# Re-pacing the attention phase: logit row placement for the fifth tile, timing of the last gate projection's evacuation, and spreading of output-projection and selection steps

A Trainium2 kernel in raw Bass, reviewed for correctness before it was run.

## The reference

~~~python
import jax, jax.numpy as jnp
from jax import lax
import numpy as np
D_MODEL = 1024
BATCH = 1
SEQ = 1024
DEPTH = 1
CHUNK = 64
D_MIX = D_MODEL
A_WIDTH = 512
A_GROUPS = 4
A_GROUP_DIM = A_WIDTH // A_GROUPS
A_BLOCK = 128
B_HEADS = 8
B_HEAD_DIM = 64
B_WIDTH = B_HEADS * B_HEAD_DIM
B_KV_DIM = B_HEAD_DIM
IDX_HEADS = 8
IDX_DIM = 64
TOPK_MAX = 256
Q_BLOCK = 128
NORM_EPS = 1e-6
NEG = -1e30
IN_SIZES = (A_WIDTH, A_WIDTH, A_WIDTH,
            B_WIDTH, B_KV_DIM, B_KV_DIM, B_WIDTH,
            IDX_HEADS * IDX_DIM, IDX_DIM, IDX_HEADS)
D_IN = 3272
kernel_name = "hybrid_sgu_dsa_chunk_causal_block"
def rmsnorm(x, g):
    x32 = x.astype(jnp.float32)
    y = x32 * lax.rsqrt(jnp.mean(x32 * x32, axis=-1, keepdims=True) + NORM_EPS)
    return (y * g.astype(jnp.float32)).astype(x.dtype)
def layernorm(x, g):
    x32 = x.astype(jnp.float32)
    mu = jnp.mean(x32, axis=-1, keepdims=True)
    var = jnp.mean(jnp.square(x32 - mu), axis=-1, keepdims=True)
    y = (x32 - mu) * lax.rsqrt(var + NORM_EPS)
    return (y * g.astype(jnp.float32)).astype(x.dtype)
def split_cols(h, sizes):
    outs, off = [], 0
    for s in sizes:
        outs.append(h[..., off:off + s])
        off += s
    return outs
def spatial_gating(u, v, v_gain, w_s, b_s):
    bsz, seq, _ = u.shape
    nb = seq // A_BLOCK
    u = jax.nn.gelu(u)
    v = jax.nn.gelu(v).reshape(bsz, nb, A_BLOCK, A_GROUPS, A_GROUP_DIM)
    v = layernorm(v, v_gain.reshape(A_GROUPS, A_GROUP_DIM))
    pos = jnp.arange(A_BLOCK)
    mask = (pos[None, :] // CHUNK) <= (pos[:, None] // CHUNK)
    w = jnp.where(mask[None], w_s, jnp.zeros_like(w_s))
    s = jnp.einsum('gij,bnjgc->bnigc', w, v) + b_s.T[None, None, :, :, None]
    return u * s.reshape(bsz, seq, A_WIDTH)
def sparse_attention(q, k, v, qi, ki, wi):
    bsz, seq = q.shape[:2]
    topk = min(TOPK_MAX, seq // 4)
    nb = seq // Q_BLOCK
    key_chunk = jnp.arange(seq) // CHUNK
    slopes = 2.0 ** (-8.0 * jnp.arange(1, B_HEADS + 1, dtype=jnp.float32) / B_HEADS)
    scale = B_HEAD_DIM ** -0.5
    ki32 = ki.astype(jnp.float32)
    gather = jax.vmap(lambda a, i: a[i])
    def to_blocks(a):
        return a.reshape(bsz, nb, Q_BLOCK, *a.shape[2:]).swapaxes(0, 1)
    def block(args):
        qb, qib, wib, qpos = args
        logits = jnp.einsum('bqhd,bsd->bqhs', qib.astype(jnp.float32), ki32)
        idx_score = jnp.einsum('bqhs,bqh->bqs', jax.nn.relu(logits), wib.astype(jnp.float32))
        qchunk = qpos // CHUNK
        admissible = key_chunk[None, :] <= qchunk[:, None]
        idx_score = jnp.where(admissible[None], idx_score, NEG)
        _, sel = lax.top_k(idx_score, topk)
        valid = (sel // CHUNK) <= qchunk[None, :, None]
        k_sel = gather(k, sel)
        v_sel = gather(v, sel)
        scores = jnp.einsum('bqhd,bqkd->bhqk', qb, k_sel).astype(jnp.float32) * scale
        dist = jnp.abs(qpos[None, :, None] - sel).astype(jnp.float32)
        scores = scores - slopes[None, :, None, None] * dist[:, None]
        scores = jnp.where(valid[:, None], scores, NEG)
        p = jax.nn.softmax(scores, axis=-1).astype(v.dtype)
        return jnp.einsum('bhqk,bqkd->bqhd', p, v_sel)
    qpos_blocks = jnp.arange(seq).reshape(nb, Q_BLOCK)
    out = lax.map(block, (to_blocks(q), to_blocks(qi), to_blocks(wi), qpos_blocks))
    return out.swapaxes(0, 1).reshape(bsz, seq, B_HEADS * B_KV_DIM)
def setup_inputs(seed: int = 0) -> dict:
    key = jax.random.key(seed)
    ks = jax.random.split(key, 11)
    f32 = jnp.float32
    return {
        "x": jax.random.normal(ks[0], (BATCH, SEQ, D_MODEL), f32),
        "norm_gain": 1.0 + 0.02 * jax.random.normal(ks[1], (DEPTH, D_MODEL), f32),
        "w_in": jax.random.normal(ks[2], (DEPTH, D_MODEL, D_IN), f32) * D_MODEL ** -0.5,
        "sgu_norm_gain": 1.0 + 0.02 * jax.random.normal(ks[3], (DEPTH, A_WIDTH), f32),
        "sgu_w": jax.random.normal(ks[4], (DEPTH, A_GROUPS, A_BLOCK, A_BLOCK), f32) * A_BLOCK ** -0.5,
        "sgu_b": 1.0 + 0.1 * jax.random.normal(ks[5], (DEPTH, A_GROUPS, A_BLOCK), f32),
        "q_norm_gain": 1.0 + 0.02 * jax.random.normal(ks[6], (DEPTH, B_HEAD_DIM), f32),
        "k_norm_gain": 1.0 + 0.02 * jax.random.normal(ks[7], (DEPTH, B_HEAD_DIM), f32),
        "idx_k_norm_gain": 1.0 + 0.02 * jax.random.normal(ks[8], (DEPTH, IDX_DIM), f32),
        "branch_norm_gain": 1.0 + 0.02 * jax.random.normal(ks[9], (DEPTH, D_MIX), f32),
        "w_out": jax.random.normal(ks[10], (DEPTH, D_MIX, D_MODEL), f32) * D_MIX ** -0.5,
    }
def reference(x, norm_gain, w_in, sgu_norm_gain, sgu_w, sgu_b, q_norm_gain, k_norm_gain,
              idx_k_norm_gain, branch_norm_gain, w_out):
    bsz, seq, _ = x.shape
    idx_w_scale = (IDX_HEADS ** -0.5) * (IDX_DIM ** -0.5)
    for l in range(DEPTH):
        h = rmsnorm(x, norm_gain[l])
        proj = jnp.einsum('bsd,de->bse', h, w_in[l])
        a_u, a_v, a_z, b_q, b_k, b_v, b_z, i_q, i_k, i_w = split_cols(proj, IN_SIZES)
        ya = spatial_gating(a_u, a_v, sgu_norm_gain[l], sgu_w[l], sgu_b[l])
        q = rmsnorm(b_q.reshape(bsz, seq, B_HEADS, B_HEAD_DIM), q_norm_gain[l])
        k = rmsnorm(b_k, k_norm_gain[l])
        qi = i_q.reshape(bsz, seq, IDX_HEADS, IDX_DIM)
        ki = layernorm(i_k, idx_k_norm_gain[l])
        wi = i_w * idx_w_scale
        yb = sparse_attention(q, k, b_v, qi, ki, wi)
        ga = branch_norm_gain[l, :A_WIDTH].reshape(A_GROUPS, A_GROUP_DIM)
        gb = branch_norm_gain[l, A_WIDTH:].reshape(B_HEADS, B_KV_DIM)
        oa = rmsnorm(ya.reshape(bsz, seq, A_GROUPS, A_GROUP_DIM), ga).reshape(bsz, seq, A_WIDTH)
        ob = rmsnorm(yb.reshape(bsz, seq, B_HEADS, B_KV_DIM), gb).reshape(bsz, seq, B_WIDTH)
        mixed = jnp.concatenate([oa * jax.nn.silu(a_z), ob * jax.nn.silu(b_z)], axis=-1)
        x = x + jnp.einsum('bse,ed->bsd', mixed, w_out[l])
    return x
_drawn_inputs = setup_inputs
def setup_inputs(seed=0):
    import zlib
    import numpy as np
    out = dict(_drawn_inputs(seed))
    spreads = {}
    factors = {'sgu_norm_gain': 8.0,
     'sgu_b': 2.994,
     'q_norm_gain': 8.0,
     'k_norm_gain': 8.0,
     'branch_norm_gain': 5.554}
    for name, (base, spread) in spreads.items():
        noise = np.random.default_rng([zlib.crc32(name.encode()), seed]).standard_normal(out[name].shape)
        drawn = base * np.exp(spread * noise) if base else spread * noise
        out[name] = __import__('jax').numpy.asarray(drawn.astype(out[name].dtype))
    for name, factor in factors.items():
        out[name] = (out[name] * factor).astype(out[name].dtype)
    return out
~~~

## The kernel before

This version passed the check below.

Parts that the change does not touch are left out, as marked.

~~~python
import itertools
from contextlib import ExitStack
import concourse.bass as bass
from concourse import mybir
F32 = mybir.dt.float32
F32R = mybir.dt.float32r
F16 = mybir.dt.float16
BF16 = mybir.dt.bfloat16
I32 = mybir.dt.int32
I8 = mybir.dt.int8
ALU = mybir.AluOpType
ACT = mybir.ActivationFunctionType
AX = mybir.AxisListType
P = 128
HALF = 64
BANK = 512
TOPK = 256
NEG = -1e30
EPS = 1e-6
BIG = 3.0e38
def hybrid_block(nc, x, norm_gain, w_in, sgu_norm_gain, sgu_w, sgu_b, q_norm_gain, k_norm_gain,
                 idx_k_norm_gain, branch_norm_gain, w_out, out):
    _, S, D = x.shape
    T = S // P
    KB = D // P
    G = sgu_w.shape[1]
    H = 8
    DH = q_norm_gain.shape[1]
    A_W = G * P
    B_W = H * DH
    T0 = TOPK // P
    IDX_SCALE = (H ** -0.5) * (DH ** -0.5)
# ... lines 33 to 38 left out
    NKV = 2 * DH
    NIK = DH + H
# ... lines 41 to 45 left out
    UNITS = unit(BZ, T - 1) + 1
    def keys(t):
        return P * (t + 1)
    WARM_0, WARM_1 = 14, 14
    IN_HALVES = 2
    ROUNDS_FROM = 2
    IQ_W_BEHIND = 1
    SPLIT = 5
    sc_off = {t: sum(keys(s) for s in range(T0, t)) for t in range(T0, T)}
    SC_COLS = sum(keys(t) for t in range(T0, T))
    ctx = ExitStack()
    with ctx:
        def psum(name, shape):
            return ctx.enter_context(nc.psum_tensor(name, shape, F32))
        def sem(name):
            return ctx.enter_context(nc.semaphore(name))
# ... lines 62 to 75 left out
        NSTAGE = 3
# ... lines 77 to 89 left out
        EARLY = 2
        FREE = 4
        TANH_FROM = 3
        PT_AT = (2, 3, 5, 6)
# ... lines 94 to 173 left out
        CONSTS = 16 * 9
# ... lines 175 to 183 left out
        q_dram = nc.dram_tensor("q_scratch", (S, B_W), F32, kind="Internal").ap()
        z_dram = nc.dram_tensor("z_scratch", (S, B_W), F32, kind="Internal").ap()
# ... lines 186 to 250 left out
        q_lo_done = sem("q_lo_done")
        s_done = sem("s_done")
        max_done = sem("max_done")
        exp_done = sem("exp_done")
# ... lines 255 to 288 left out
        Q_AT, MIX_AT, YT_AT = 4, 0, (6, 2)
        HALF_THEN_Q = (2, 3)
# ... lines 291 to 298 left out
                if h == MIX_AT and t > 1:
                    tp_plan += [("m", t - 2, 0), ("m", t - 2, 1)]
                if h == Q_AT and t + 1 < T:
                    tp_plan.append(("q", t + 1))
                tp_plan += [("p", t, h, g) for g in range(1 + (t >= 4))]
        tp_plan += [("m", T - 2, 0), ("m", T - 2, 1), ("y", T - 1, 1), ("m", T - 1, 0), ("m", T - 1, 1)]
        tp_wide = range(tp_plan.index(("q", 0)), tp_plan.index(("p", 3, 4, 0)) + 1)
        tp_slot = {}
        for n, key in enumerate(tp_plan):
            if n == 0 or n == tp_wide.stop:
                turn = itertools.cycle(range(2))
            elif n == tp_wide.start:
                turn = itertools.cycle((n % 2, 1 - n % 2, 2))
            tp_slot[key] = next(turn)
        third_users = [key for key in tp_plan if tp_slot[key] == 2]
        STEPS_BZ = [3] + [2] * 14 + [1]
        assert sum(STEPS_BZ) == KB * (T - FREE)
        last_units = {}
        for m in range(len(STEPS_BZ)):
            for n in range(sum(STEPS_BZ[:m]), sum(STEPS_BZ[:m + 1])):
                if n % KB == KB - 1:
                    last_units[m] = FREE + n // KB
        FIRST_HALF_W_AT = {2: FREE, 5: FREE + 1, 9: FREE + 2, 13: FREE + 3}
        W_AT = (16, 16, 17, 17, 18, 21, 21, 22)
        BY_POOL = 5
        def pv_bank(n):
            return ps_lg[1][:, BANK:2 * BANK] if n < 2 * EARLY else ps_pv[:, :]
        def x_part(t):
            return t + min(t, IN_HALVES)
        def x_blocks(t):
            return (slice(0, 4), slice(4, KB)) if t < IN_HALVES else (slice(0, KB),)
        def head_no(t, h):
            return H * t + h
        groups_before = {t: H * t + H * max(0, t - 4) for t in range(T + 1)}
        def last_group(m):
            t, h = divmod(m, H)
            return t, h, int(t >= 4)
        def group_no(t, h, g):
            return groups_before[t] + h * (1 + (t >= 4)) + g
        def tp_release(key):
            kind = key[0]
            if kind == "k":
                return k_lo_done, key[1] + 1
            if kind == "w":
                return sguT_copied, 1
            if kind == "qi":
                return qi_lo_done, 2 * (key[1] - T0) + 2
            if kind == "sgu":
                return gate_ready, key[1] + 1
            if kind == "q":
                return q_lo_done, 2 * key[1] + 2
            if kind == "m":
                return m_lo_done, 2 * key[1] + key[2] + 1
# ... lines 352 to 365 left out
        def _(sp):
# ... lines 367 to 371 left out
            def load_w(c, k):
# ... lines 373 to 376 left out
                if c < O1:
                    src = w_in[0, P * k:P * (k + 1), chunk_src[c]:chunk_src[c] + BANK]
                else:
                    src = w_out[0, P * k:P * (k + 1), BANK * (c - O1):BANK * (c - O1 + 1)]
                sp.dma_start(stage[:, n % NSTAGE, :], src).then_inc(stage_loaded[n % NSTAGE], 16)
            def rows(t):
# ... lines 383 to 411 left out
            def store_z(t):
                sp.wait_ge(proj_evac, unit(BZ, t) + 1)
                sp.dma_start(z_dram[P * t:P * (t + 1), :],
                             nat[:, unit(BZ, t) % 2, :]).then_inc(z_stored[t % 2], 16)
# ... lines 416 to 465 left out
            def store_out(t):
                sp.wait_ge(out_ready, 2 * (t + 1))
                sp.dma_start(out[0, rows(t), :].rearrange("p (k c) -> p k c", c=P),
                             res[t]).then_inc(out_stored, 16)
            sp.wait_ge(proj_done, UNITS)
            load_res(0)
            for i in range(2):
# ... lines 473 to 490 left out
        def _(pool):
# ... lines 492 to 508 left out
            def k_rows(t):
                rows = kvi[:, t % 2, :]
                pool.wait_ge(proj_evac, unit(KVI, t) + 1)
                pool.tensor_copy(v_hl[:, t, 0:DH], rows[:, DH:NKV]).then_inc(kvi_used, 1)
                pool.tensor_scalar(idx_w[:, t, :], rows[:, NKV + DH:N0], IDX_SCALE, 1.0,
# ... lines 514 to 546 left out
            def au(t):
                pool.wait_ge(proj_evac, unit(AU, t) + 1)
                pool.wait_ge(gate_ready, t + 1)
                pool.tensor_tensor(y_a[:, t, :], y_a[:, t, :], nat[:, unit(AU, t) % 2, :],
# ... lines 551 to 561 left out
            def mix_a(t):
                pool.wait_ge(proj_evac, unit(AZ, t) + 1)
                pool.wait_ge(ya_normed, t + 1)
                pool.tensor_tensor(y_a[:, t, :], y_a[:, t, :], nat[:, unit(AZ, t) % 2, :],
# ... lines 566 to 627 left out
        def _(act):
# ... lines 629 to 660 left out
            def hi_x(t):
                for i, ks in enumerate(x_blocks(t)):
                    act.wait_ge(xT_done, x_part(t) + i + 1)
                    act.copy(xT_hi[:, ks, P * t:P * (t + 1)],
                             ps_lg[t % 2][:, :].rearrange("p (k s) -> p k s", k=KB)[:, ks, :]).then_inc(x_hi_done, 1)
            def evac_kvi(t):
                u = unit(KVI, t)
# ... lines 668 to 672 left out
                act.activation(kvi[:, t % 2, :], ps_proj[u % 2][:, 0:N0], ACT.Copy,
                               scale=rstd_x[:, t:t + 1]).then_inc(proj_evac, 1)
            def hi_k(t):
                act.wait_ge(kT_done, t + 1)
                if t == 0:
                    act.wait_ge(consts_loaded, CONSTS)
                slot = ps_tp[tp_slot[("k", t)]]
                act.activation(k_hh[:, P * t:P * (t + 1)], slot[:, 0:P], ACT.Copy,
                               scale=gk[:, 0:1]).then_inc(k_hi_done, 1)
                act.activation(ki_hh[:, P * t:P * (t + 1)], slot[:, P:2 * P], ACT.Copy,
                               scale=gik[:, 0:1]).then_inc(k_hi_done, 1)
            hi_x(0)
# ... lines 685 to 715 left out
            def evac(c, t):
# ... lines 717 to 729 left out
                act.activation(nat[:, u % 2, :], ps_proj[u % 2][:, :], func[c],
                               scale=rstd_x[:, t:t + 1]).then_inc(proj_evac, 1)
            def tanh_z(t):
                u = unit(BZ, t)
                act.wait_ge(proj_done, u + 1)
                act.wait_ge(half_rstd_ready, 1)
                act.wait_ge(z_stored[t % 2], 16 * (t // 2))
                act.activation(nat[:, u % 2, :], ps_proj[u % 2][:, :], ACT.Tanh,
                               scale=half_rstd[:, t:t + 1]).then_inc(z_tanh, 1)
            def hi_qi(t):
                if t >= T0 + 2:
                    act.wait_ge(logits_done, H * (t - T0 - 1))
                act.wait_ge(qiT_done, t - T0 + 1)
                for odd in range(2):
                    bank = ps_tp[tp_slot[("qi", t)]][HALF * odd:HALF * (odd + 1), :]
                    act.copy(qi_stack[t % 2][0:HALF, odd:H:2, :],
                             bank.rearrange("p (h s) -> p h s", h=H // 2)).then_inc(qi_hi_done, 1)
            def relus(t, n):
                for h in range(H):
                    if h == 2 and t + 1 < T:
                        hi_qi(t + 1)
                    if h == 4:
                        hi_w(n)
                    m = H * (t - T0) + h
                    act.wait_ge(logits_done, m + 1)
                    if m >= 2:
                        act.wait_ge(score_acc, m - 1)
                    act.activation(relu_sb[:, m % 2, 0:keys(t)], ps_lg[m % 2][:, 0:keys(t)],
                                   ACT.Relu).then_inc(relu_done, 1)
            for t in range(T0, T):
                if t == T0 + 1:
                    hi_qi(T0)
                if t > T0 + 1:
                    relus(t - 2, KB * BQ + t - T0 + 2)
                if t == T0 + 1:
                    for k in range(2, 4):
                        hi_w(KB * BQ + k)
                evac(IQ, t)
                if t == T0:
                    hi_k(T - 1)
                    act.wait_ge(sguT_done, 1)
                    act.copy(wT_sgu[:, :, :], ps_tp[tp_slot[("w", 0)]][:, :].rearrange(
                        "p (g i) -> p g i", g=G)).then_inc(sguT_copied, 1)
                if t == T0:
                    for k in range(2):
                        hi_w(KB * BQ + k)
            def w_and(c, t):
                hi_w(KB * (c + 1) + t)
            counts = T - SPLIT
            def count_round(r):
                act.wait_ge(cand_ready, r + 1)
                for i, t in enumerate(range(SPLIT, T)):
                    if i == 2:
                        act.wait_ge(act_counted, counts * r + 1)
                    act.activation(ps_lg[i % 2][:, 0:keys(t)], score[:, sc_off[t]:sc_off[t] + keys(t)], ACT.Sign,
                                   bias=cand[:, t:t + 1].bitcast(F32), scale=-1.0,
                                   accum_out=sign_sum[:, i:i + 1]).then_inc(act_counted, 1)
            def hi_q(t):
                if t >= 2:
                    act.wait_ge(s_done, H * (t - 1))
                act.wait_ge(qT_done, t + 1)
                for odd in range(2):
                    half = slice(HALF * odd, HALF * (odd + 1))
                    act.activation(q_stack[t % 2][0:HALF, odd:H:2, :],
                                   ps_tp[tp_slot[("q", t)]][half, :].rearrange("p (h s) -> p h s", h=H // 2),
                                   ACT.Copy, scale=gq[half, 0:1]).then_inc(q_hi_done, 1)
# ... lines 796 to 804 left out
            for c in (AV, AU, AZ, BZ):
                for t in range(T if c != BZ else FREE):
                    if (c, t) == (BZ, TANH_FROM):
                        tanh_z(t)
# ... lines 809 to 815 left out
            def exps(t, h):
                m = head_no(t, h)
                act.wait_ge(max_done, m + 1)
                if m >= 2 * H and h == 0:
                    act.wait_ge(den_done, 2 * (t - 1) - 1)
                rows = probs[m % 2][:, 0:t + 1, :]
                act.activation(rows, rows, ACT.Exp,
                               bias=negmax[:, t % 2, h:h + 1], scale=-1.0,
                               accum_out=den[:, t % 2, h:h + 1]).then_inc(exp_done, 1)
            def hi_pT(t, h):
                m = head_no(t, h)
                for g in range(1 + (t >= 4)):
                    blocks = slice(4 * g, min(t + 1, 4 * g + 4))
                    nb = blocks.stop - blocks.start
                    act.wait_ge(pT_done, group_no(t, h, g) + 1)
                    if g == 0 and m == 4 * H:
# ... lines 832 to 865 left out
            for t in range(T):
                for h in range(H):
# ... lines 868 to 877 left out
                    if m + 1 < T * H:
                        exps(*divmod(m + 1, H))
                    if m in last_units:
                        tanh_z(last_units[m])
                    if m in FIRST_HALF_W_AT:
                        w_and(BZ, FIRST_HALF_W_AT[m])
# ... lines 884 to 893 left out
        def _(pe):
            issued, slot_user = [], {}
            def tp(key):
                assert tp_plan[len(issued)] == key
                slot = tp_slot[key]
                if slot in slot_user:
# ... lines 900 to 903 left out
            def xT(t):
# ... lines 905 to 907 left out
                for ks in x_blocks(t):
                    for k in range(KB)[ks]:
                        mm = pe.transpose(ps_lg[t % 2][:, P * k:P * (k + 1)], x_in[:, t % 4, P * k:P * (k + 1)],
                                          ident[:, :])
                    mm.then_inc(xT_done, 1)
            def project(c, t, between=lambda k: None):
                for k in range(KB):
                    between(k)
                    project_block(c, t, k)
            def project_block(c, t, k):
                u = unit(c, t)
                n = N0 if c == KVI else BANK
                if c == KVI:
                    for i, ks in enumerate(x_blocks(t)):
                        if k == ks.start:
                            pe.wait_ge(x_lo_done, x_part(t) + i + 1)
                if k == 0:
                    if u >= 2:
                        pe.wait_ge(proj_evac, u - 1)
                if t == (T0 if c == IQ else 0):
                    pe.wait_ge(w_lo_done, KB * c + k + 1)
                hi, lo = w_hi[c % 2], w_lo[c % 2]
                rows = slice(P * t, P * (t + 1))
                for i, (a, b) in enumerate(((xT_hi, hi), (xT_lo, hi), (xT_hi, lo))):
                    mm = pe.matmul(ps_proj[u % 2][:, 0:n], a[:, k, rows], b[:, k, 0:n],
                                   start=(k == 0 and i == 0), stop=(k == KB - 1 and i == 2))
                if k == KB - 1:
                    mm.then_inc(proj_done, 1)
            def kT(t):
                bank = tp(("k", t))
                for i in range(2):
                    pe.wait_ge(khat_done, 2 * t + i + 1)
                    mm = pe.transpose(bank[:, P * i:P * (i + 1)],
                                      khat[:, i, :, :].rearrange("p a d -> p (a d)"), ident[:, :])
                mm.then_inc(kT_done, 1)
            def four_pairs(bank, rows):
                for j in range(H // 2):
                    mm = pe.transpose(bank[:, P * j:P * (j + 1)], rows[:, P * j:P * (j + 1)], ident[:, :])
                return mm
            def qiT(t):
                pe.wait_ge(proj_evac, unit(IQ, t) + 1)
                four_pairs(tp(("qi", t)), nat[:, unit(IQ, t) % 2, :]).then_inc(qiT_done, 1)
            def dot_keys(bank, stack, h, hh, ll, n):
                for a in range(0, n, BANK):
                    b = min(n, a + BANK)
                    pe.matmul(bank[:, a:b], stack[:, h, :], hh[:, a:b], start=True, stop=False)
                    mm = pe.matmul(bank[:, a:b], stack[:, h, :], ll[:, a:b], start=False, stop=True)
                return mm
            def logit(t, h):
                if t == T0 and h == 0:
                    pe.wait_ge(x_lo_done, x_part(T))
                    pe.wait_ge(k_lo_done, T)
                m = H * (t - T0) + h
                pe.wait_ge(qi_lo_done, 2 * (t - T0) + h % 2 + 1)
                if m >= 2:
                    pe.wait_ge(relu_done, m - 1)
                dot_keys(ps_lg[m % 2], qi_stack[t % 2], h, ki_hh, ki_ll, keys(t)).then_inc(logits_done, 1)
            def index(t):
                def between(k):
                    if T0 <= t:
                        logit(t, k)
                    if k == (2 if t <= T0 else 1) and t + 1 < T:
                        qiT(t + 1)
                return between
            def keep_busy(n):
                for _ in range(n):
                    pe.transpose(ps_tp[0][:, 0:P], ident[:, :], ident[:, :])
            pe.wait_ge(ident_ready, 1)
            keep_busy(WARM_0)
            xT(0)
            keep_busy(WARM_1)
            def within(t):
                def between(k):
                    if k == 4 and t == 1:
                        xT(2)
                    if k == 4 and t >= 2:
                        kT(t - 2)
                return between
# ... lines 986 to 994 left out
            for t in range(T0, T):
# ... lines 996 to 999 left out
                if t == T0:
                    kT(T - 1)
                    pe.wait_ge(sgu_loaded, 16)
                    bank = tp(("w", 0))
                    for g in range(G):
                        mm = pe.transpose(bank[:, P * g:P * (g + 1)], sgu_raw[:, g, :], ident[:, :])
                    mm.then_inc(sguT_done, 1)
            def sgu(t):
                pe.wait_ge(vgain_done, t + 1)
                pe.wait_ge(sguT_masked, 1)
                bank = tp(("sgu", t))
                for g in range(G):
                    mm = pe.matmul(bank[:, P * g:P * (g + 1)], wT_sgu[:, g, :],
                                   nat[:, unit(AV, t) % 2, P * g:P * (g + 1)], start=True, stop=True)
                mm.then_inc(sgu_done, 1)
            for t in range(T):
                if t < 2:
                    project(BQ, t, index(T - 2 + t))
                else:
                    project(BQ, t)
            for t in range(T):
                project(AV, t)
                if t > 1:
                    sgu(t - 2)
            for t in range(T):
                project(AU, t)
                if t < 2:
                    sgu(T - 2 + t)
            def qT(t):
                pe.wait_ge(q_loaded[t % 2], 16 * (t // 2 + 1))
                four_pairs(tp(("q", t)), q_in[t % 2][:, :]).then_inc(qT_done, 1)
            def scores(t, h):
                m = head_no(t, h)
                if h < 2:
                    pe.wait_ge(q_lo_done, 2 * t + h + 1)
                if m >= 2:
                    pe.wait_ge(max_done, m - 1)
                if m == 4 * H:
                    pe.wait_ge(*tp_release(third_users[-1]))
                dot_keys(ps_lg[m % 2], q_stack[t % 2], h, k_hh, k_ll, keys(t)).then_inc(s_done, 1)
            def pT(t, h):
                m = head_no(t, h)
                pe.wait_ge(exp_done, m + 1)
                for g in range(1 + (t >= 4)):
                    bank = tp(("p", t, h, g))
                    for b in range(4 * g, min(t + 1, 4 * g + 4)):
                        mm = pe.transpose(bank[:, P * (b % 4):P * (b % 4 + 1)], probs[m % 2][:, b, :],
                                          ident[:, :])
                    mm.then_inc(pT_done, 1)
            def pv(j):
                t, h = divmod(2 * j, H)
                pe.wait_ge(pT_lo_done, group_no(t, h + 1, t >= 4) + 1)
                if j == 4 * EARLY:
                    pe.wait_ge(proj_evac, UNITS)
                if j > 0 and j % 2 == 0:
                    pe.wait_ge(yT_copied, j // 2)
                out_cols = slice(2 * P * (j % 2), 2 * P * (j % 2 + 1))
                for b in range(t + 1):
                    for i, part in enumerate((xT_hi, xT_lo)):
                        mm = pe.matmul(pv_bank(j // 2)[:, out_cols], v_hl[:, b, :],
                                       probsT(part, 2 * j)[:, b, :], start=(b == 0 and i == 0),
                                       stop=(b == t and i == 1))
                mm.then_inc(pv_done, 1)
            def turn_y(t, half):
                n = 2 * t + half
                pe.wait_ge(yT_copied, n + 1)
                bank = tp(("y", t, half))
                for h in range(4):
                    mm = pe.transpose(bank[:, P * h:P * (h + 1)], yT[:, h, :], ident[:, :])
                mm.then_inc(yT_done, 1)
            def mT(t, g):
                if g == 1:
                    pe.wait_ge(mixB_done, t + 1)
                bank = tp(("m", t, g))
                for j in range(4):
                    rows = y_a[:, t, P * j:P * (j + 1)] if g == 0 else yb[t % 2][:, j, :]
                    mm = pe.transpose(bank[:, P * j:P * (j + 1)], rows, ident[:, :])
                mm.then_inc(mT_done, 1)
            def out_block(t, n, k):
                hi, lo = w_hi[(O1 + n) % 2], w_lo[(O1 + n) % 2]
                for i, (a, b) in enumerate(((mixT_hi, hi), (mixT_lo, hi), (mixT_hi, lo))):
                    mm = pe.matmul(out_bank(t, n), a[:, k, :], b[:, k, :],
                                   start=(k == 0 and i == 0), stop=(k == KB - 1 and i == 2))
                return mm
            def out_steps(t):
                for n in range(2):
                    for k in range(KB):
                        if k == 0:
                            pe.wait_ge(m_lo_done, 2 * t + 2)
                            if t == T - 2 and n == 1:
                                pe.wait_ge(max_done, T * H)
                            elif 2 * t + n > 0:
                                pe.wait_ge(out_ready, 2 * t + n)
                        if t == 0:
                            pe.wait_ge(w_lo_done, KB * (O1 + n) + k + 1)
                            if n == 0 and k == 0:
                                pe.wait_ge(proj_evac, UNITS)
                        mm = out_block(t, n, k)
                        if k == KB - 1:
                            mm.then_inc(out_acc, 1)
                        yield
            for t in range(T):
                project(AZ, t)
            for t in range(FREE):
                if t == 2:
                    qT(0)
                project(BZ, t)
            def last_projections():
                for t in range(FREE, T):
                    for k in range(KB):
                        project_block(BZ, t, k)
                        yield
            pe.wait_ge(act_counted, (T - SPLIT) * 32)
            scores(0, 0)
            scores(0, 1)
            def steps_at(t, h):
                if t == 2:
                    return 2
                if h == 0:
                    return 2 if t == 3 else 0
                return 3 if h == 7 or h == 5 and t < T - 1 else 2
            steps_left = 2 * KB - sum(steps_at(T - 1, h) for h in range(H))
            pending = last_projections()
            for t in range(T):
                for h in range(H):
                    m = head_no(t, h)
                    steps = STEPS_BZ[m] if m < len(STEPS_BZ) else steps_at(t, h)
                    for i in range(steps):
                        if i == steps - 1:
                            if h == Q_AT and t + 1 < T and t not in HALF_THEN_Q:
                                qT(t + 1)
                            if h == YT_AT[0]:
                                turn_y(t, 0)
                            if h == YT_AT[1] and t > 0:
                                turn_y(t - 1, 1)
                        next(pending, None)
                    if h == Q_AT and t in HALF_THEN_Q:
                        qT(t + 1)
                    if h == MIX_AT and t > 1:
                        mT(t - 2, 0)
                        mT(t - 2, 1)
                        pending = out_steps(t - 2)
# ... lines 1142 to 1159 left out
            mT(T - 1, 1)
            for blocks in (range(4), range(4, KB)):
                for n in range(2):
                    for k in blocks:
                        pe.wait_ge(m_lo_done, 2 * T - 1 + (k >= 4))
                        last = out_block(T - 1, n, k)
# ... lines 1166 to 1168 left out
        def _(dve):
# ... lines 1170 to 1174 left out
            def lo_x(t):
                rows = slice(P * t, P * (t + 1))
                for i, ks in enumerate(x_blocks(t)):
                    dve.wait_ge(x_hi_done, x_part(t) + i + 1)
                    dve.tensor_tensor(xT_lo[:, ks, rows], ps_lg[t % 2][:, :].rearrange("p (k s) -> p k s", k=KB)[:, ks, :],
                                      xT_hi[:, ks, rows].bitcast(F32), ALU.subtract).then_inc(x_lo_done, 1)
            def k_stats(t):
                rows = kvi[:, t % 2, :]
                dve.wait_ge(proj_evac, unit(KVI, t) + 1)
                if t >= 2:
                    dve.wait_ge(krstd_done, t - 1)
# ... lines 1186 to 1211 left out
            dve.scalar_tensor_tensor(out=near[:, :], in0=dist_i[:, S - TOPK:S], scalar=-1.0,
                                     in1=dist_i[:, S - TOPK:S], op0=ALU.mult,
                                     op1=ALU.min).then_inc(dist_ready, 1)
            def lo_w(n):
                raw, gain, hi, lo = w_block(n)
# ... lines 1217 to 1246 left out
            def sum_heads(t, n):
                row = score[:, sc_off[t]:sc_off[t] + keys(t)]
                for h in range(H):
# ... lines 1250 to 1256 left out
                    if h == 0:
                        dve.wait_ge(kvi_used, 3 * T)
                        dve.tensor_scalar(row, r, idx_w[:, t, 0:1], None, ALU.mult).then_inc(score_acc, 1)
                    else:
                        dve.wait_ge(score_acc, m)
# ... lines 1262 to 1284 left out
            def count_tile(t, against=cand):
# ... lines 1286 to 1289 left out
                if n >= len(hits):
                    dve.wait_ge(tile_counted, n - len(hits) + 1)
                return dve.tensor_scalar(hits[n % len(hits)][:, 0:keys(t)], score[:, sc_off[t]:sc_off[t] + keys(t)],
                                         against[:, t:t + 1].bitcast(F32), None, ALU.is_ge, ALU.add,
# ... lines 1294 to 1355 left out
            def av_stats(t):
                rows = nat[:, unit(AV, t) % 2, :]
                dve.wait_ge(proj_evac, unit(AV, t) + 1)
                for g in range(G):
                    last = dve.bn_stats(bn6[:, g, :], rows[:, P * g:P * (g + 1)])
# ... lines 1361 to 1379 left out
            def q_norm(t):
                heads = nat[:, unit(BQ, t) % 2, :].rearrange("p (h d) -> p h d", h=H)
                dve.wait_ge(proj_evac, unit(BQ, t) + 1)
                dve.wait_ge(q_step, 3 * t + 3)
                dve.tensor_tensor(heads, heads, qr[:, :].unsqueeze(2).broadcast_to([P, H, DH]),
# ... lines 1385 to 1393 left out
            LATE = 4
            def lo_q(t):
                for odd in range(2):
                    dve.wait_ge(q_hi_done, 2 * t + odd + 1)
                    half = slice(HALF * odd, HALF * (odd + 1))
                    dve.scalar_tensor_tensor(
                        out=q_stack[t % 2][HALF:P, odd:H:2, :],
                        in0=ps_tp[tp_slot[("q", t)]][half, :].rearrange("p (h s) -> p h s", h=H // 2),
                        scalar=gq[half, 0:1], in1=q_stack[t % 2][0:HALF, odd:H:2, :].bitcast(F32),
                        op0=ALU.mult, op1=ALU.subtract).then_inc(q_lo_done, 1)
            def background(first, last):
# ... lines 1405 to 1414 left out
            for t in range(T):
# ... lines 1416 to 1421 left out
                if t == 1:
                    background(True, False)
                    q_norm(0)
                if t >= 2:
                    lo_w(KB * AV + t)
                q_sums(t)
                if t == 0:
                    continue
                background(True, False)
                q_norm(t)
                background(False, t >= ROUNDS_FROM)
            for t in range(T):
                av_stats(t)
                lo_w(KB * AU + t)
                if t > 1:
                    gate(t - 2)
                background(True, True)
            for t in range(T):
                if t < 2:
                    gate(T - 2 + t)
                lo_w(KB * AZ + t)
                if t > 0:
                    ya_square(t - 1)
                background(True, True)
            for t in range(T):
                if t == 0:
                    ya_square(T - 1)
                lo_w(KB * BZ + t)
                background(True, True)
            for t in range(TANH_FROM - 1):
                lo_w(KB * O1 + t)
                background(True, True)
            while work["last"] or work["tiles"][0] < LATE:
                background(True, True)
            def late_steps():
                for t in range(LATE, SPLIT):
                    yield from select(t)
                    yield
                yield from after_ties()
                yield
                for t in range(SPLIT, T):
                    yield from select(t)
                    yield
            late = late_steps()
            LATE_AT = ((2, 4, 6), (0, 1), (1, 2, 7), (1, 2, 5, 6), (1, 2, 5, 6), (0, 1, 2, 5, 6), (1, 2, 3, 5), ())
            def twice_silu(t):
                u = unit(BZ, t)
                rows = nat[:, u % 2, :]
                dve.wait_ge(z_tanh, t - TANH_FROM + 1)
                dve.scalar_tensor_tensor(out=rows, in0=rows, scalar=1.0, in1=ps_proj[u % 2][:, :],
                                         op0=ALU.add, op1=ALU.mult).then_inc(proj_evac, 1)
            def bias_max(t, h):
                m = head_no(t, h)
                dve.wait_ge(s_done, m + 1)
                if m >= 2:
                    dve.wait_ge(pT_done, group_no(*last_group(m - 2)) + 1)
                if t < T0:
                    d = near[:, TOPK - keys(t):TOPK]
                else:
                    if h == 0:
                        dve.wait_ge(mask_ready, t - T0 + 1)
                    d = score[:, sc_off[t]:sc_off[t] + keys(t)]
                blocks = lambda v: v.rearrange("p (b s) -> p b s", s=P)
                dve.tensor_tensor_reduce(probs[m % 2][:, 0:t + 1, :], blocks(ps_lg[m % 2][:, 0:keys(t)]), blocks(d),
                                         -(2.0 ** -(h + 1)), BIG, ALU.add, ALU.min,
                                         negmax[:, t % 2, h:h + 1]).then_inc(max_done, 1)
            def lo_pT(t, h):
                m = head_no(t, h)
                for g in range(1 + (t >= 4)):
                    blocks = slice(4 * g, min(t + 1, 4 * g + 4))
                    nb = blocks.stop - blocks.start
                    dve.wait_ge(pT_hi_done, group_no(t, h, g) + 1)
                    dve.tensor_tensor(probsT(xT_lo, m)[:, blocks, 0:P],
                                      ps_tp[tp_slot[("p", t, h, g)]][:, 0:P * nb].rearrange(
                                          "p (b s) -> p b s", b=nb),
                                      probsT(xT_hi, m)[:, blocks, 0:P].bitcast(F32),
                                      ALU.subtract).then_inc(pT_lo_done, 1)
            def y_rows(t, half):
                n = 2 * t + half
                if half == 0 and t > 1:
                    dve.wait_ge(mT_done, 2 * (t - 1))
                rows = yb[t % 2][:, 2 * half:2 * half + 2, :].rearrange("p k (a d) -> p k a d", d=DH)
                dve.wait_ge(yT_done, n + 1)
                parts = ps_tp[tp_slot[("y", t, half)]][:, :].rearrange("p (k a i d) -> p k a d i", a=2, i=2, d=DH)
                dve.tensor_reduce(rows, parts, AX.X, ALU.add).then_inc(y_half, 1)
# ... lines 1507 to 1535 left out
            for t in range(T):
                for h in range(H):
# ... lines 1538 to 1557 left out
                    if t >= 4 and m + 2 < T * H:
                        bias_max(*divmod(m + 2, H))
                    if m in last_units:
                        twice_silu(last_units[m])
                    if m in FIRST_HALF_W_AT:
                        lo_w(KB * O1 + FIRST_HALF_W_AT[m])
# ... lines 1564 to 1587 left out
_INS = ["x", "norm_gain", "w_in", "sgu_norm_gain", "sgu_w", "sgu_b", "q_norm_gain", "k_norm_gain",
        "idx_k_norm_gain", "branch_norm_gain", "w_out"]
_OUTS = [((1, 1024, 1024), "float32")]
def kernel(**inputs):
# ... lines 1592 to 1597 left out
    for name in _INS:
        a = _np.ascontiguousarray(inputs[name])
        arrays[f"in_{name}_dram"] = a
        args.append(nc.dram_tensor(f"in_{name}_dram", a.shape, _mybir.dt.from_np(a.dtype), kind="ExternalInput").ap())
    for i, (shape, dtype) in enumerate(_OUTS):
        dt = _mybir.dt.from_np(_np.dtype(dtype))
        args.append(nc.dram_tensor(f"out_{i}_dram", shape, dt, kind="ExternalOutput").ap())
# ... lines 1605 to 1609 left out
~~~

## The change

The change trims stalls in the attention phase. The 640-key rows of tile 4 now start at column 128 of their PSUM pair, so each row is cut into matmuls of 384 and 256 columns instead of 512 and 128. The evacuation of the last `BZ` unit moves one head later, and the first output block waits only for the unit that shares its bank. Output-projection steps are spread more evenly by giving head 0 one step and dropping the extra step at head 5, and one late selection step moves earlier.

~~~diff
--- before.py
+++ after.py
@@ -316,9 +316,10 @@
         last_units = {}
         for m in range(len(STEPS_BZ)):
             for n in range(sum(STEPS_BZ[:m]), sum(STEPS_BZ[:m + 1])):
                 if n % KB == KB - 1:
-                    last_units[m] = FREE + n // KB
+                    last_units[m + (n == len(range(FREE, T)) * KB - 1)] = FREE + n // KB
+        assert (UNITS - 1) % 2 == 1
         FIRST_HALF_W_AT = {2: FREE, 5: FREE + 1, 9: FREE + 2, 13: FREE + 3}
         W_AT = (16, 16, 17, 17, 18, 21, 21, 22)
         BY_POOL = 5
         def pv_bank(n):
@@ -326,8 +327,12 @@
         def x_part(t):
             return t + min(t, IN_HALVES)
         def x_blocks(t):
             return (slice(0, 4), slice(4, KB)) if t < IN_HALVES else (slice(0, KB),)
+        def row_at(t):
+            return P if t == 4 else 0
+        def lg_row(m, t):
+            return ps_lg[m % 2][:, row_at(t):row_at(t) + keys(t)]
         def head_no(t, h):
             return H * t + h
         groups_before = {t: H * t + H * max(0, t - 4) for t in range(T + 1)}
         def last_group(m):
@@ -753,9 +758,9 @@
                     m = H * (t - T0) + h
                     act.wait_ge(logits_done, m + 1)
                     if m >= 2:
                         act.wait_ge(score_acc, m - 1)
-                    act.activation(relu_sb[:, m % 2, 0:keys(t)], ps_lg[m % 2][:, 0:keys(t)],
+                    act.activation(relu_sb[:, m % 2, 0:keys(t)], lg_row(m, t),
                                    ACT.Relu).then_inc(relu_done, 1)
             for t in range(T0, T):
                 if t == T0 + 1:
                     hi_qi(T0)
@@ -946,13 +951,14 @@
                 return mm
             def qiT(t):
                 pe.wait_ge(proj_evac, unit(IQ, t) + 1)
                 four_pairs(tp(("qi", t)), nat[:, unit(IQ, t) % 2, :]).then_inc(qiT_done, 1)
-            def dot_keys(bank, stack, h, hh, ll, n):
-                for a in range(0, n, BANK):
-                    b = min(n, a + BANK)
-                    pe.matmul(bank[:, a:b], stack[:, h, :], hh[:, a:b], start=True, stop=False)
-                    mm = pe.matmul(bank[:, a:b], stack[:, h, :], ll[:, a:b], start=False, stop=True)
+            def dot_keys(m, stack, t, h, hh, ll):
+                row, cut = lg_row(m, t), BANK - row_at(t)
+                for a, b in ((0, min(cut, keys(t))), (cut, keys(t))):
+                    if a < b:
+                        pe.matmul(row[:, a:b], stack[:, h, :], hh[:, a:b], start=True, stop=False)
+                        mm = pe.matmul(row[:, a:b], stack[:, h, :], ll[:, a:b], start=False, stop=True)
                 return mm
             def logit(t, h):
                 if t == T0 and h == 0:
                     pe.wait_ge(x_lo_done, x_part(T))
@@ -960,9 +966,9 @@
                 m = H * (t - T0) + h
                 pe.wait_ge(qi_lo_done, 2 * (t - T0) + h % 2 + 1)
                 if m >= 2:
                     pe.wait_ge(relu_done, m - 1)
-                dot_keys(ps_lg[m % 2], qi_stack[t % 2], h, ki_hh, ki_ll, keys(t)).then_inc(logits_done, 1)
+                dot_keys(m, qi_stack[t % 2], t, h, ki_hh, ki_ll).then_inc(logits_done, 1)
             def index(t):
                 def between(k):
                     if T0 <= t:
                         logit(t, k)
@@ -1035,9 +1041,9 @@
                 if m >= 2:
                     pe.wait_ge(max_done, m - 1)
                 if m == 4 * H:
                     pe.wait_ge(*tp_release(third_users[-1]))
-                dot_keys(ps_lg[m % 2], q_stack[t % 2], h, k_hh, k_ll, keys(t)).then_inc(s_done, 1)
+                dot_keys(m, q_stack[t % 2], t, h, k_hh, k_ll).then_inc(s_done, 1)
             def pT(t, h):
                 m = head_no(t, h)
                 pe.wait_ge(exp_done, m + 1)
                 for g in range(1 + (t >= 4)):
@@ -1092,9 +1098,9 @@
                                 pe.wait_ge(out_ready, 2 * t + n)
                         if t == 0:
                             pe.wait_ge(w_lo_done, KB * (O1 + n) + k + 1)
                             if n == 0 and k == 0:
-                                pe.wait_ge(proj_evac, UNITS)
+                                pe.wait_ge(proj_evac, UNITS - 1)
                         mm = out_block(t, n, k)
                         if k == KB - 1:
                             mm.then_inc(out_acc, 1)
                         yield
@@ -1115,10 +1121,10 @@
             def steps_at(t, h):
                 if t == 2:
                     return 2
                 if h == 0:
-                    return 2 if t == 3 else 0
-                return 3 if h == 7 or h == 5 and t < T - 1 else 2
+                    return 2 if t == 3 else 1
+                return 3 if h == 7 else 2
             steps_left = 2 * KB - sum(steps_at(T - 1, h) for h in range(H))
             pending = last_projections()
             for t in range(T):
                 for h in range(H):
@@ -1462,9 +1468,9 @@
                 for t in range(SPLIT, T):
                     yield from select(t)
                     yield
             late = late_steps()
-            LATE_AT = ((2, 4, 6), (0, 1), (1, 2, 7), (1, 2, 5, 6), (1, 2, 5, 6), (0, 1, 2, 5, 6), (1, 2, 3, 5), ())
+            LATE_AT = ((2, 4, 6, 7), (0, 1), (1, 2, 7), (1, 2, 5, 6), (1, 2, 5, 6), (0, 1, 2, 5, 6), (1, 2, 5), ())
             def twice_silu(t):
                 u = unit(BZ, t)
                 rows = nat[:, u % 2, :]
                 dve.wait_ge(z_tanh, t - TANH_FROM + 1)
@@ -1481,9 +1487,9 @@
                     if h == 0:
                         dve.wait_ge(mask_ready, t - T0 + 1)
                     d = score[:, sc_off[t]:sc_off[t] + keys(t)]
                 blocks = lambda v: v.rearrange("p (b s) -> p b s", s=P)
-                dve.tensor_tensor_reduce(probs[m % 2][:, 0:t + 1, :], blocks(ps_lg[m % 2][:, 0:keys(t)]), blocks(d),
+                dve.tensor_tensor_reduce(probs[m % 2][:, 0:t + 1, :], blocks(lg_row(m, t)), blocks(d),
                                          -(2.0 ** -(h + 1)), BIG, ALU.add, ALU.min,
                                          negmax[:, t % 2, h:h + 1]).then_inc(max_done, 1)
             def lo_pT(t, h):
                 m = head_no(t, h)
~~~

## The check

The check is the build for the chip, then a run in the instruction-level simulator with its race detector on. The run must end, and the outputs must be finite and agree with the reference within bounds. The ways it can end:

A. it passes
B. a data race: two accesses to the same memory (SBUF, PSUM or DRAM) that nothing orders, a PSUM bank conflict among them
C. a semaphore race: a wait that different increments can meet, or an increment or clear that is not ordered with a wait and can change what the wait sees
D. deadlock or hang: instructions wait on each other for ever, whether the build finds the cycle, the simulator stops, or the run times out
E. NaN or inf turns up in an output or on the way
F. wrong values: finite, but they differ from the reference by more than the check allows
G. a read of memory that was never written or still holds another tile's data, or an access out of bounds
H. the build refuses the kernel: no space, an operand or instruction that the hardware rules do not allow, or a check of the builder such as low-precision accumulation
I. the chip stops the program with an error

## The review, before the run

**Tile 4 rows.** `row_at(4)` is 128, so `lg_row` covers columns 128..768 and `cut` is 384. The matmuls write 128..512 (first bank) and 512..768 (second bank), so neither crosses a bank. Other tiles keep their old pieces; at t=3 the second piece is empty. The visible readers, the Relu in `relus` and `bias_max`, use the same `lg_row`. Safe.

**Neighbours in those banks.** The second banks of `ps_lg` appear to be lent to the third transpose slot and to early `pv_bank`. The wait at `m == 4 * H` on `tp_release(third_users[-1])` and the `yT_copied` waits in `pv` still precede use. Only the width inside an already owned bank grows. Safe.

**Last BZ unit.** `STEPS_BZ` puts n=31 at m=15, so `last_units` becomes {3:4, 7:5, 11:6, 16:7}. ACT and DVE read the same dictionary, so `z_tanh` and `proj_evac` counts are unchanged. `tanh_z(7)` waits for `proj_done`, which PE issues at m=15. `out_steps(0)` now waits for `UNITS - 1`. The new assert puts the last unit in `ps_proj[1]`, and the chained `out_ready` waits suggest that the output uses the other bank. `pv(8)` still waits for `UNITS`. This is plausible, although `out_bank` and the SP order around `store_z(7)` are not visible.

**LATE_AT.** The totals are 25 before and after. Steps only move earlier, and the last still falls at t=6, h=5, before `bias_max(7, 0)`, which is issued at h=6. Safe.

**Output steps.** `out_steps(t)` yields 16 times, and its last step carries `mm.then_inc(out_acc, 1)` for n=1. In the PE loop the `next(pending, None)` calls of head 0 come before `pending = out_steps(t - 2)`. Head 0's steps therefore belong to the previous generator.
- `out_steps(0)`: t=2 h1..7 gives 14, and t=3 h0 gives 2. Total 16.
- `out_steps(1)`: t=3 h1..7 gives 12+3=15, and t=4 h0 gives 1. Total 16.
- `out_steps(2)` to `out_steps(4)`: 15+1 each. Total 16.
- `out_steps(5)`: t=7 h1..7 gives 15, and the tail must supply the sixteenth.

The tail's count is `steps_left = 2 * KB - sum(steps_at(T - 1, h) for h in range(H))`. Before the change, head 0 contributed 0, so the sum was 0+12+3=15 and `steps_left` was 1. Now head 0 contributes 1, the sum is 16 and `steps_left` is 0. That head-0 step at t=7 was spent finishing `out_steps(4)`. The sum should skip head 0. One step of `out_steps(5)`, n=1 k=7, is never issued if the hidden tail draws exactly `steps_left` steps, as the name suggests.

**Consequence.** The dropped step holds the matmul with `stop` and the twelfth `out_acc` increment. The evacuation of block (5,1) would wait for `out_acc` 12, so `out_ready` stays at 11. PE then enters `out_steps(6)`, whose first step executes `pe.wait_ge(out_ready, 2 * t + n)` with value 12. PE waits on the evacuation, and the evacuation waits on a matmul that PE has skipped. `store_out(5)` also needs `out_ready` 12. Nothing can issue the missing increment, so the run stops rather than giving wrong values.

**Least trust.** `steps_left` against the new head-0 step. Only a tail that drains `pending` to exhaustion would save it.

**Numerics and build.** Only the column split of independent outputs changes, so no sum is reordered. Slices are in range and the new assert holds with an even number of units.

Chances: A 14%, B 4%, C 1%, D 76%, E 1%, F 2%, G 1%, H 1%, I 0%.

Forecast: D.

## The result

The version deadlocked.

~~~text
DeadlockException: Deadlock detected!
simulate(): machine quiescent with 10 timeline(s) still parked — deadlock:
  core 0 I-2160: parked on SemWait { wait: SyncWait { sync_type: semaphore, id: 203, ant_name: Some("out_acc"), wait_mode: sem_ge_imm, wait_value: Some(12), wait_reg: None }, receive_overhead_ns: 4 }
  core 0 I-356: parked on SemWait { wait: SyncWait { sync_type: semaphore, id: 204, ant_name: Some("out_ready"), wait_mode: sem_ge_imm, wait_value: Some(12), wait_reg: None }, receive_overhead_ns: 0 }
  core 0 I-5687: parked on SemWait { wait: SyncWait { sync_type: semaphore, id: 202, ant_name: Some("m_lo_done"), wait_mode: sem_ge_imm, wait_value: Some(14), wait_reg: None }, receive_overhead_ns: 12 }
  core 0 I-7680: parked on SemWait { wait: SyncWait { sync_type: semaphore, id: 203, ant_name: Some("out_acc"), wait_mode: sem_ge_imm, wait_value: Some(12), wait_reg: None }, receive_overhead_ns: 7 }
  core 0 I-7682: parked on DeviceAcquire { device: Engine { engine: DVE, component: WAIT_STAGE }, role: OTHER, parts: DeviceParts { mask: 65535, mode: 0 } }
  core 0 I-7684: parked on DeviceAcquire { device: Engine { engine: DVE, component: WAIT_STAGE }, role: OTHER, parts: DeviceParts { mask: 65535, mode: 0 } }
  core 0 I-7686: parked on DeviceAcquire { device: Engine { engine: DVE, component: WAIT_STAGE }, role: OTHER, parts: DeviceParts { mask: 65535, mode: 0 } }
  core 0 I-7688: parked on DeviceAcquire { device: Engine { engine: DVE, component: WAIT_STAGE }, role: OTHER, parts: DeviceParts { mask: 65535, mode: 0 } }
  core 0 I-7690: parked on DeviceAcquire { device: Engine { engine: DVE, component: WAIT_STAGE }, role: OTHER, parts: DeviceParts { mask: 65535, mode: 0 } }
  core 0 I-916: parked on SemWait { wait: SyncWait { sync_type: semaphore, id: 187, ant_name: Some("y_half"), wait_mode: sem_ge_imm, wait_value: Some(16), wait_reg: None }, receive_overhead_ns: 8 }
  Core 0: DVE waits for PE, PE waits for DVE.
  Core 0: DVE is stuck at I-7680 (TensorTensor, kernel.py:1531): out_acc (Sem203) is 11 and must be >= 12. PE I-5717 (Matmult, kernel.py:1087) would add 1, but comes 29 instructions after I-5687, where PE is stuck; 3 more instructions would add to it.
  Core 0: PE is stuck at I-5687 (EventSemaphore, just before kernel.py:1087): m_lo_done (Sem202) is 12 and must be >= 14. DVE I-7682 (TensorTensor, kernel.py:1520) would add 1, but comes 1 instruction after I-7680, where DVE is stuck; 3 more instructions would add to it.
[cut]
~~~

## The repair

A later version passed the same check. Against the failing version:

~~~diff
--- before.py
+++ after.py
@@ -311,19 +311,19 @@
                 turn = itertools.cycle((n % 2, 1 - n % 2, 2))
             tp_slot[key] = next(turn)
         third_users = [key for key in tp_plan if tp_slot[key] == 2]
         STEPS_BZ = [3] + [2] * 14 + [1]
         assert sum(STEPS_BZ) == KB * (T - FREE)
         last_units = {}
         for m in range(len(STEPS_BZ)):
             for n in range(sum(STEPS_BZ[:m]), sum(STEPS_BZ[:m + 1])):
                 if n % KB == KB - 1:
-                    last_units[m + (n == len(range(FREE, T)) * KB - 1)] = FREE + n // KB
+                    last_units[m + (n == KB * (T - FREE) - 1)] = FREE + n // KB
         assert (UNITS - 1) % 2 == 1
         FIRST_HALF_W_AT = {2: FREE, 5: FREE + 1, 9: FREE + 2, 13: FREE + 3}
         W_AT = (16, 16, 17, 17, 18, 21, 21, 22)
         BY_POOL = 5
         def pv_bank(n):
             return ps_lg[1][:, BANK:2 * BANK] if n < 2 * EARLY else ps_pv[:, :]
         def x_part(t):
             return t + min(t, IN_HALVES)
         def x_blocks(t):
@@ -1118,19 +1118,19 @@
             pe.wait_ge(act_counted, (T - SPLIT) * 32)
             scores(0, 0)
             scores(0, 1)
             def steps_at(t, h):
                 if t == 2:
                     return 2
                 if h == 0:
                     return 2 if t == 3 else 1
                 return 3 if h == 7 else 2
-            steps_left = 2 * KB - sum(steps_at(T - 1, h) for h in range(H))
+            steps_left = 2 * KB - sum(steps_at(T - 1, h) for h in range(1, H))
             pending = last_projections()
             for t in range(T):
                 for h in range(H):
                     m = head_no(t, h)
                     steps = STEPS_BZ[m] if m < len(STEPS_BZ) else steps_at(t, h)
                     for i in range(steps):
                         if i == steps - 1:
                             if h == Q_AT and t + 1 < T and t not in HALF_THEN_Q:
                                 qT(t + 1)
~~~

## Which parts matter

Each of these was run through the same check:

- only the part of the repair at lines 320 to 320 (from `last_units[m + (n == len(range(FREE, T)) * KB - 1)] = FREE + n // KB`) of the failing version: deadlocked, as before
- only the part of the repair at lines 1127 to 1127 (from `steps_left = 2 * KB - sum(steps_at(T - 1, h) for h in range(H))`) of the failing version: passed the check

## Why

The fault is that `steps_at` was changed while the line that counts from it, `steps_left = 2 * KB - sum(steps_at(T - 1, h) for h in range(H))`, was left alone.

Each `out_steps(t)` yields 2 * 8 = 16 times. Its last step issues the matmul with `stop=True` for n = 1, k = 7, and `mm.then_inc(out_acc, 1)`. In the PE loop, the steps of a head run before `pending = out_steps(t - 2)` is set at `MIX_AT` = 0. A step given to head 0 therefore goes to the previous generator. At t = 7 that step is the sixteenth of `out_steps(4)`. Heads 1 to 7 then give `out_steps(5)` 6 * 2 + 3 = 15 steps, so one is owed after the loop.

Before the change, head 0 at t = 7 counted 0, the sum over `range(H)` was 15, and `steps_left` was 1. After it, head 0 counts 1, the sum is 16, and `steps_left` is 0. The owed step is never issued.

The semaphores agree. Tiles 0 to 5 should bring `out_acc` to 12, but the tool reads 11. It finds four instructions still to add to it (I-5717 and "3 more"). That makes 15, where two blocks for each of eight tiles need 16.

The order on the two engines is as follows.
- On DVE, I-7680 waits for `out_acc` >= 12. I-7682, which would raise `m_lo_done`, comes after it.
- On PE, I-5687 waits for `m_lo_done` >= 14. The value is `2 * t + 2` with t = 6, so this is `out_steps(6)`, and `m_lo_done` is 12. I-5717, the next instruction that raises `out_acc`, comes after it.

DVE thus waits for PE and PE for DVE. I-5717 is not the rightful twelfth increment; that one belonged to the step that was skipped. Passing the `m_lo_done` wait would not free PE either. The same step next waits for `out_ready` >= 12, which rests on the block (5, 1) that was never finished. The parked wait for `out_ready` 12 matches `store_out(5)`.

The repair line with `range(1, H)` cures this. It counts only the heads whose steps go to the generator set at t = 7, so `steps_left` is 16 - 15 = 1 again and the last step is issued. Run alone, that line passed the check. It restores the missing work and does not merely quiet the checker.

The repair line at 320 has nothing to do with the fault. `len(range(FREE, T)) * KB` and `KB * (T - FREE)` are the same number, and that line alone deadlocked as before.

The rest of the change stayed in the passing version: the shifted rows of tile 4, the later `last_units` entry, `UNITS - 1`, and the moved `LATE_AT` step. None of it caused the stop.

The tail that draws `steps_left` steps and the DVE functions at lines 1520 and 1531 are left out above, so their exact order is known only from the tool. The tool does not name the engines of I-2160, I-356 and I-916. Keeping the old `steps_at` would also make the counts agree; this was not run.

## On a chip

On a chip the kernel would hang as well: the next `out_acc` increment stands on PE behind an `m_lo_done` wait, and the next `m_lo_done` increment stands on DVE behind its `out_acc` wait, so DVE and PE would hold each other until the execution timeout. This rests on the code, the tool message and the Trainium skill's page "Debugging Trainium Hangs", which names an unsatisfiable set of semaphore waits as a cause of hangs.

## The review in hindsight

The review was right in cause and letter. The deciding step was to charge each head's steps to the generator that is live when `next(pending, None)` runs. It saw that head 0's steps "belong to the previous generator", and then recomputed `steps_left` as 0 against one step still owed. Its prediction that `out_acc` would lack its twelfth increment is the 11 that the tool reports.

The place where PE parks was off. The review wrote that PE enters `out_steps(6)`, "whose first step executes `pe.wait_ge(out_ready, 2 * t + n)`". That wait is in the step, but the step's first wait is `pe.wait_ge(m_lo_done, 2 * t + 2)`, printed four lines higher, and PE parked there at 14. The next `m_lo_done` increment sits on DVE behind the `out_acc` wait, in lines left out above, so that closing of the cycle could not be read. The `out_ready` wait it named is a second one that would have held PE just the same.

## What to carry to other kernels

When a change re-paces work that a generator hands out in steps, recount for each generator how many `next` calls it gets between its creation and its replacement, including every remainder computed elsewhere from the same table. A slot that runs before the generator is swapped belongs to the old one and must not be counted for the new one. A call such as `next(pending, None)` hides a surplus, while a shortage drops the last step and with it the semaphore increment it carries. When a deadlock report shows a cycle, also compare the semaphore's value plus all remaining increments with the total expected, since a short total points to an instruction that was never issued.
